# A change to a kernel

A Trainium2 kernel in Tile. Each change is traced through the code before it is run; then its result is given, and at the end why.

## The inputs

From the reference program:

~~~python
D_MODEL = 1024
BATCH = 1
SEQ = 1024
DEPTH = 1
CHUNK = 64
Q_BLOCK = 128
D_MIX = D_MODEL
SB_HEADS = 8
SB_HEAD_DIM = 64
DSA_HEADS = 8
DSA_HEAD_DIM = 64
DSA_KV_RANK = 128
IDX_HEADS = 8
IDX_DIM = 64
DSA_MAX_TOPK = 256
D_FF = 4 * D_MODEL
N_BUCKETS = 32
MAX_DISTANCE = 128
EPS = 1e-6
SB_QKV = 3 * SB_HEADS * SB_HEAD_DIM
DSA_Q = DSA_HEADS * DSA_KV_RANK
DSA_KV = DSA_KV_RANK
IDX_Q = IDX_HEADS * IDX_DIM
IDX_K = IDX_DIM
IDX_W = IDX_HEADS
D_IN_PROJ = SB_QKV + DSA_Q + DSA_KV + IDX_Q + IDX_K + IDX_W
SPLITS = [SB_QKV, SB_QKV + DSA_Q, SB_QKV + DSA_Q + DSA_KV,
          SB_QKV + DSA_Q + DSA_KV + IDX_Q, SB_QKV + DSA_Q + DSA_KV + IDX_Q + IDX_K]
kernel_name = "hybrid_stickbreak_dsa_adaln_trunk"
_drawn_inputs = setup_inputs
def setup_inputs(seed: int = 0) -> dict:
    key = jax.random.key(seed)
    ks = jax.random.split(key, 20)
    f32 = jnp.float32
    def nrm(k, shape, scale):
        return jax.random.normal(k, shape, f32) * scale
    def gain(k, shape):
        return 1.0 + 0.02 * jax.random.normal(k, shape, f32)
    return {
        "x": nrm(ks[0], (BATCH, SEQ, D_MODEL), 1.0),
        "c": nrm(ks[1], (BATCH, D_MODEL), 1.0),
        "w_mod": nrm(ks[2], (DEPTH, D_MODEL, 6 * D_MODEL), 0.5 * D_MODEL ** -0.5),
        "b_mod": nrm(ks[3], (DEPTH, 6 * D_MODEL), 0.02),
        "g_attn": gain(ks[4], (DEPTH, D_MODEL)),
        "w_in": nrm(ks[5], (DEPTH, D_MODEL, D_IN_PROJ), D_MODEL ** -0.5),
        "kv_norm_g": gain(ks[6], (DEPTH, DSA_KV_RANK)),
        "w_uv": nrm(ks[7], (DEPTH, DSA_HEADS, DSA_KV_RANK, DSA_HEAD_DIM), DSA_KV_RANK ** -0.5),
        "g_out_a": gain(ks[8], (DEPTH, SB_HEADS * SB_HEAD_DIM)),
        "g_out_b": gain(ks[9], (DEPTH, DSA_HEADS * DSA_HEAD_DIM)),
        "w_out": nrm(ks[10], (DEPTH, D_MIX, D_MODEL), D_MIX ** -0.5),
        "g_mlp": gain(ks[11], (DEPTH, D_MODEL)),
        "w_up": nrm(ks[12], (DEPTH, D_MODEL, D_FF), D_MODEL ** -0.5),
        "w_down": nrm(ks[13], (DEPTH, D_FF, D_MODEL), D_FF ** -0.5),
        "rel_bias": nrm(ks[14], (N_BUCKETS, DSA_HEADS), 0.2),
        "g_final": gain(ks[15], (D_MODEL,)),
    }
def setup_inputs(seed=0):
    import zlib
    import numpy as np
    out = dict(_drawn_inputs(seed))
    spreads = {}
    factors = {'g_attn': 5.461,
     'kv_norm_g': 8.0,
     'g_out_a': 8.0,
     'g_out_b': 8.0,
     'g_mlp': 6.756,
     'rel_bias': 5.292,
     'g_final': 2.839}
    for name, (base, spread) in spreads.items():
        noise = np.random.default_rng([zlib.crc32(name.encode()), seed]).standard_normal(out[name].shape)
        drawn = base * np.exp(spread * noise) if base else spread * noise
        out[name] = __import__('jax').numpy.asarray(drawn.astype(out[name].dtype))
    for name, factor in factors.items():
        out[name] = (out[name] * factor).astype(out[name].dtype)
    return out
~~~

## The kernel

This version passes the check below.

~~~python
from contextlib import ExitStack
import concourse.bass as bass
import concourse.tile as tile
from concourse import mybir
from concourse.masks import make_identity
from concourse._compat import with_exitstack
F32 = mybir.dt.float32
F32R = mybir.dt.float32r
BF16 = mybir.dt.bfloat16
I32 = mybir.dt.int32
AF = mybir.ActivationFunctionType
OP = mybir.AluOpType
PSUM = bass.MemoryType.PSUM
DRAM = bass.MemoryType.DRAM
P = 128
S = 1024
D = 1024
KT = 8
HD = 64
NB = 8
DFF = 4096
TOPK = 256
EPS = 1e-6
NEG = -1e30
LOW = -1e38
BIG = 3e38
C_Q, C_K, C_V, C_DQ, C_KV, C_IQ, C_IK = 0, 512, 1024, 1536, 2560, 2688, 3200
FFG = 4
DVE_BLOCKS, ACT_BLOCKS = (2, 3, 4, 5, 6), (7,)
TK0 = 2
MCD = 1
MC = {j: (j,) for j in range(8)}
DQ = [1] * 16 + [0] * 16
TK = [1, 1, 2] * 10 + [1, 1]
DBG = {}
@with_exitstack
def tile_trunk(ctx: ExitStack, tc: tile.TileContext, x, w_mod, w_in, w_uv, w_out, w_up, w_down,
               rel_bias, onehot, cT, b_modT, b_mod, g_attnT, g_mlpT, g_oT, kv_gT, g_final, out):
    nc = tc.nc
    V, A, G, T, SY = nc.vector, nc.scalar, nc.gpsimd, nc.tensor, nc.sync
    def dbg(name, ap):
        if name in DBG:
            SY.dma_start(DBG[name], ap)
    cp = ctx.enter_context(tc.tile_pool(name="const", bufs=1))
    hp = ctx.enter_context(tc.tile_pool(name="hpool", bufs=32))
    wp = ctx.enter_context(tc.tile_pool(name="wpool", bufs=2))
    dp = ctx.enter_context(tc.tile_pool(name="dram", bufs=1, space=DRAM))
    c_sb = cp.tile([P, 8], F32, name="c_sb")
    A.dma_start(c_sb, cT)
    bmT = cp.tile([P, 48], F32, name="bmT")
    A.dma_start(bmT, b_modT)
    gaT = cp.tile([P, 8], F32, name="gaT")
    A.dma_start(gaT, g_attnT)
    ident = cp.tile([P, P], F32, name="ident")
    make_identity(nc, ident)
    identb = cp.tile([P, P], BF16, name="identb")
    V.tensor_copy(identb, ident)
    ones = cp.tile([P, P], F32, name="ones")
    V.memset(ones, 1.0)
    mhalf = cp.tile([P, 1], F32, name="mhalf")
    V.memset(mhalf, -0.5)
    causal = cp.tile([P, P], BF16, name="causal")
    G.memset(causal, 0.0)
    G.affine_select(out=causal, in_=causal, compare_op=OP.is_gt, fill=NEG, base=0,
                    pattern=[[-1, P]], channel_multiplier=1)
    chunkm = cp.tile([P, P], BF16, name="chunkm")
    V.memset(chunkm, 0.0)
    V.memset(chunkm[0:64, 64:128], NEG)
    modT = cp.tile([P, 48], F32, name="modT")
    c_act = cp.tile([P, 8], F32, name="c_act")
    A.activation(c_act, c_sb, AF.Sigmoid)
    V.tensor_tensor(c_act, c_act, c_sb, op=OP.mult)
    def rstd(dst, ss, n):
        G.tensor_scalar(dst, ss, 1.0 / n, EPS, op0=OP.mult, op1=OP.add)
        G.tensor_tensor(dst, dst, mhalf[:, 0:1], op=OP.pow)
    def row_rstd(ps, cols, sqs, n, st):
        nt = sqs[0].shape[1] // P
        for j in range(nt):
            for t, sq in enumerate(sqs):
                T.matmul(cols[:, j:j + 1], sq[:, j * P:(j + 1) * P], ones[:, 0:1], start=t == 0, stop=t == len(sqs) - 1)
        V.tensor_scalar(st[:, 0:nt], cols[:, 0:nt], 1.0 / n, EPS, op0=OP.mult, op1=OP.add)
        G.tensor_tensor(st[:, 0:nt], st[:, 0:nt], mhalf[:, 0:1].to_broadcast([P, nt]), op=OP.pow)
        for j in range(nt):
            T.matmul(ps[:, j * P:(j + 1) * P], st[:, j:j + 1].to_broadcast([P, P]), ident, start=True, stop=True)
    def split(hi, lo, src, hi_eng=None, lo_eng=None):
        if hi_eng is V:
            V.tensor_copy(hi, src)
        else:
            A.activation(hi, src, AF.Copy)
        (lo_eng or V).tensor_tensor(lo, src, hi.bitcast(F32), op=OP.subtract)
    def load_split(shape, src, name, hi_tag=None, lo_tag=None, raw_tag=None, scale=None):
        hp_, ht, hb = hi_tag or (wp, "wh", 2)
        lp_, lt, lb = lo_tag or (wp, "wl", 2)
        rp_, rt, rb_ = raw_tag or (wp, "wr", 2)
        raw = rp_.tile(shape, F32, tag=rt, bufs=rb_, name=f"wr{name}")
        SY.dma_start(raw, src)
        hi = hp_.tile(shape, F32R, tag=ht, bufs=hb, name=f"wh{name}")
        lo = lp_.tile(shape, F32R, tag=lt, bufs=lb, name=f"wl{name}")
        if scale is not None:
            V.tensor_tensor(raw, raw, scale, op=OP.mult)
        A.activation(hi, raw, AF.Copy)
        G.tensor_tensor(lo, raw, hi.bitcast(F32), op=OP.subtract)
        return hi, lo
    def mm3(ps, ah, al, bh, bl, start, stop):
        T.matmul(ps, ah, bh, start=start, stop=False)
        T.matmul(ps, ah, bl, start=False, stop=False)
        T.matmul(ps, al, bh, start=False, stop=stop)
    scr = {n: dp.tile([P, S], F32, name=f"o_{n}") for n in range(8)}
    dqd = {h: dp.tile([P, S], F32, name=f"dq_{h}") for h in range(8)}
    biasd = dp.tile([8, 384], F32, name="biasd")
    x1d = dp.tile([S, D], F32, name="x1d")
    gated = {n: dp.tile([1, S], F32, name=f"gate_{n}") for n in (16, 40)}
    hTh, hTl = {}, {}
    widths = {b: P * (b + 1) for b in range(NB)}
    with ExitStack() as pctx:
        bp = pctx.enter_context(tc.tile_pool(name="bpool", bufs=1))
        pp = pctx.enter_context(tc.tile_pool(name="psb", bufs=1, space=PSUM))
        def ztile(name):
            return pp.tile([P, S], F32, tag="z", bufs=2, name=name)
        def pjtile(name):
            return pp.tile([P, 512], F32, tag="tr", bufs=3, name=name)
        def trtile(name):
            return pp.tile([P, 512], F32, tag="tr", bufs=3, name=name)
        def avtile(name):
            return pp.tile([P, 512], F32, tag="av", bufs=1, name=name)
        def big(name, dt=F32):
            return bp.tile([P, S], dt, tag="wkL", bufs=4, name=name)
        def wktile(name, n):
            if n > 512:
                return big(name)
            return bp.tile([P, 512], F32, tag="wkS", bufs=4, name=name)
        def qktile(name):
            return bp.tile([P, S], F32R, tag="qk", bufs=6, name=name)
        def kltile(name):
            return bp.tile([P, S], F32R, tag="kl", bufs=2, name=name)
        def vtile(name):
            return bp.tile([P, 2, 4, P], F32R, tag="va", bufs=5, name=name)
        def zwin(n):
            if n <= 512:
                return 0, [(0, n)]
            return 512 - n // 2, [(0, n // 2), (n // 2, n)]
        wi = w_in.rearrange("(kt p) n -> p kt n", p=P)
        def wsplit(c0, name, m=P):
            return load_split([P, KT, m], wi[:, :, c0:c0 + m], name)
        def proj(ps, w, hf, m=P, c0=0, c1=512, kts=range(KT)):
            hi, lo = w
            for kt in kts:
                mm3(ps, hi[:, kt, :m], lo[:, kt, :m], hTh[kt, hf][:, c0:c1], hTl[kt, hf][:, c0:c1],
                    kt == 0, kt == KT - 1)
        xs = []
        for tt in range(8):
            xt = big(f"x{tt}") if tt < 4 else bp.tile([P, S], F32, tag="va", bufs=5, name=f"x{tt}")
            SY.dma_start(xt, x[tt * P:(tt + 1) * P, :])
            xs.append(xt)
        w_ik = wsplit(C_IK, "ik", 72)
        w_iq = wsplit(C_IQ, "iq0")
        wm = w_mod.rearrange("(kt p) n -> p kt n", p=P)
        raws = {}
        for kt in range(KT):
            for ct in (kt, 8 + kt):
                for u in range(2):
                    raws[ct, u] = hp.tile([P, 4, P], F32, tag="h", name=f"wm{ct}_{u}")
                    SY.dma_start(raws[ct, u], wm[:, 4 * u:4 * u + 4, ct * P:(ct + 1) * P])
        xnT = {}
        for hf in range(2):
            for t4 in range(4):
                tt = hf * 4 + t4
                xt = xs[tt]
                st = bp.tile([P, 2], F32, tag="st", bufs=4, name=f"xst{tt}")
                jk = bp.tile([P, D], mybir.dt.uint8, tag="jka", bufs=1, name=f"xjk{tt}")
                A.activation(jk, xt, AF.Square, accum_out=st[:, 0:1])
                rstd(st[:, 1:2], st[:, 0:1], D)
                V.tensor_scalar(xt, xt, st[:, 1:2], None, op0=OP.mult)
            for kt in range(KT):
                ps = trtile(f"xT{hf}_{kt}")
                for t4 in range(4):
                    T.transpose(ps[:, t4 * P:(t4 + 1) * P], xs[hf * 4 + t4][:, kt * P:(kt + 1) * P], ident)
                if hf == 0:
                    xnT[kt] = qktile(f"xnT{kt}") if kt < 6 else kltile(f"xnT{kt}")
                dst = xnT[kt].bitcast(F32)[:, hf * 512:(hf + 1) * 512]
                if kt % 2:
                    A.activation(dst, ps, AF.Copy)
                else:
                    V.tensor_copy(dst, ps)
        A1 = cp.tile([P, 8], F32, name="A1")
        ikps = ztile("ikps")
        iqps = ztile("iqps")
        for kt in range(KT):
            acc = bp.tile([P, 2, P], F32, tag="wt", bufs=2, name=f"macc{kt}")
            for s_, ct in ((1, 8 + kt), (0, kt)):
                for k in range(KT):
                    r = raws[ct, k // 4][:, k % 4, :]
                    if k == 0:
                        V.tensor_scalar(acc[:, s_, :], r, c_act[:, 0:1], None, op0=OP.mult)
                    else:
                        V.scalar_tensor_tensor(acc[:, s_, :], r, c_act[:, k:k + 1], acc[:, s_, :], op0=OP.mult, op1=OP.add)
            ps = trtile(f"pm{kt}")
            for s_ in range(2):
                T.matmul(ps[:, s_:s_ + 1], acc[:, s_, :], ones[:, 0:1], start=True, stop=True)
            V.tensor_tensor(modT[:, kt:kt + 1], ps[:, 0:1], bmT[:, kt:kt + 1], op=OP.add)
            V.tensor_tensor(modT[:, 8 + kt:9 + kt], ps[:, 1:2], bmT[:, 8 + kt:9 + kt], op=OP.add)
            V.scalar_tensor_tensor(A1[:, kt:kt + 1], modT[:, 8 + kt:9 + kt], 1.0, gaT[:, kt:kt + 1],
                                   op0=OP.add, op1=OP.mult)
            for hf in range(2):
                hTh[kt, hf] = hp.tile([P, 512], F32R, tag="h", name=f"hh{kt}_{hf}")
                hTl[kt, hf] = hp.tile([P, 512], F32R, tag="h", name=f"hl{kt}_{hf}")
                src = xnT[kt].bitcast(F32)[:, hf * 512:(hf + 1) * 512]
                A.activation(hTh[kt, hf], src, AF.Identity, bias=modT[:, kt:kt + 1], scale=A1[:, kt:kt + 1])
                A.activation(src, src, AF.Identity, bias=modT[:, kt:kt + 1], scale=A1[:, kt:kt + 1])
                G.tensor_tensor(hTl[kt, hf], src, hTh[kt, hf].bitcast(F32), op=OP.subtract)
            for hf in range(2):
                proj(ikps[:72, hf * 512:(hf + 1) * 512], w_ik, hf, 72, kts=(kt,))
            for hf, c0 in ((0, 256), (1, 0)):
                proj(iqps[:, hf * 512 + c0:(hf + 1) * 512], w_iq, hf, P, c0, 512, kts=(kt,))
        dbg("hTh0", hTh[0, 0].bitcast(F32))
        kvg = cp.tile([P, 1], F32, name="kvg")
        SY.dma_start(kvg, kv_gT)
        rb = cp.tile([32, 8], F32, name="rb")
        SY.dma_start(rb, rel_bias)
        ikd = qktile("ikd")
        ikl = kltile("ikl")
        iwT = big("iwT")
        for hf in range(2):
            cs = slice(hf * 512, hf * 512 + 512)
            ps = ikps[:, cs]
            A.activation(ikd[0:64, cs], ps[0:64], AF.Copy)
            A.activation(ikd[64:128, cs], ps[0:64], AF.Copy)
            A.activation(iwT[64:72, cs], ps[64:72], AF.Copy)
            V.tensor_tensor(ikl[0:64, cs], ps[0:64], ikd[0:64, cs].bitcast(F32), op=OP.subtract)
            V.tensor_tensor(ikl[64:128, cs], ps[0:64], ikd[0:64, cs].bitcast(F32), op=OP.subtract)
        iw = cp.tile([P, NB, 8], F32, name="iw")
        ps = avtile("iwps")
        for b in range(2, NB):
            T.transpose(ps[:, b * 8:b * 8 + 8], iwT[64:72, b * P:(b + 1) * P], ident[64:72, 64:72])
        V.tensor_scalar(iw[:, 2:, :], ps[:, 16:64].rearrange("p (b j) -> p b j", j=8), 8.0 ** -0.5, None, op0=OP.mult)
        sc24 = bp.tile([P, S], F32, name="sc24")
        sc = {2: sc24[:, 0:384], 4: sc24[:, 384:1024]}
        for b in (3, 5, 6, 7):
            sc[b] = bp.tile([P, widths[b]], F32, name=f"sc{b}")
        def stack_q(ps, cs, te, to):
            A.activation(te[0:64, cs], ps[0:64], AF.Copy)
            A.activation(to[64:128, cs], ps[64:128], AF.Copy)
            V.tensor_tensor(te[64:128, cs], ps[0:64], te[0:64, cs].bitcast(F32), op=OP.subtract)
            V.tensor_tensor(to[0:64, cs], ps[64:128], to[64:128, cs].bitcast(F32), op=OP.subtract)
        def qk2(z, qs, kd, kl, par, qc, n, mask=False):
            r = slice(64 * par, 64 * par + 64)
            off, parts = zwin(n)
            for c0, c1 in parts:
                dst = z[:, off + c0:off + c1]
                last = mask and c1 == n
                T.matmul(dst, qs[:, qc], kd[:, c0:c1], start=True, stop=False)
                T.matmul(dst, qs[r, qc], kl[r, c0:c1], start=False, stop=not last)
                if last:
                    T.matmul(z[:, off + n - P:off + n], identb, causal, start=False, stop=True)
            return z[:, off:off + n]
        def mod_chunk(c):
            c0 = 2048 + 512 * c
            acc = wktile(f"m2acc{c}", 512)
            for k2 in range(4):
                raw = bp.tile([P, 2, 512], F32, tag="va", bufs=5, name=f"m2raw{c}_{k2}")
                SY.dma_start(raw, wm[:, 2 * k2:2 * k2 + 2, c0:c0 + 512])
                for u in range(2):
                    k = 2 * k2 + u
                    if k == 0:
                        V.tensor_scalar(acc, raw[:, 0, :], c_act[:, 0:1], None, op0=OP.mult)
                    else:
                        V.scalar_tensor_tensor(acc, raw[:, u, :], c_act[:, k:k + 1], acc, op0=OP.mult, op1=OP.add)
            return acc
        def mod_finish(c, acc):
            c0 = 2048 + 512 * c
            ps = pjtile(f"m2ps{c}")
            if c in (0, 1, 6, 7):
                row = wktile(f"m2row{c}", 512)[0:1, :]
                SY.dma_start(row, b_mod[None, c0:c0 + 512])
                T.matmul(ps[0:1, :], ones[:, 0:1], acc, start=True, stop=True)
                V.tensor_tensor(row, ps[0:1, :], row, op=OP.add)
                SY.dma_start(gated[16 if c < 2 else 40][:, (c % 2) * 512:(c % 2 + 1) * 512], row)
            else:
                for j in range(4):
                    T.matmul(ps[:, j:j + 1], acc[:, j * P:(j + 1) * P], ones[:, 0:1], start=True, stop=True)
                t0 = 16 + 4 * c
                V.tensor_tensor(modT[:, t0:t0 + 4], ps[:, 0:4], bmT[:, t0:t0 + 4], op=OP.add)
        mods = []
        for t in range(4):
            te = qktile(f"iqe{t}")
            to = qktile(f"iqo{t}")
            w = wsplit(C_IQ + t * P, f"iq{t}") if t else None
            for hf, c0 in ((0, 256), (1, 0)):
                if t == 0:
                    ps = iqps[:, hf * 512:(hf + 1) * 512]
                else:
                    ps = pjtile(f"iq{t}_{hf}")
                    proj(ps[:, c0:512], w, hf, P, c0, 512)
                stack_q(ps[:, c0:512], slice(hf * 512 + c0, hf * 512 + 512), te, to)
            for par, qs in ((0, te), (1, to)):
                j = 2 * t + par
                for b in range(2, NB):
                    n = widths[b]
                    z = qk2(ztile(f"iz{j}_{b}"), qs, ikd, ikl, par, slice(b * P, (b + 1) * P), n)
                    r = wktile(f"ir{j}_{b}", n)
                    A.activation(r[:, :n], z, AF.Relu, scale=0.125)
                    if j == 0:
                        V.tensor_scalar(sc[b], r[:, :n], iw[:, b, 0:1], None, op0=OP.mult)
                    else:
                        V.scalar_tensor_tensor(sc[b], r[:, :n], iw[:, b, j:j + 1], sc[b], op0=OP.mult, op1=OP.add)
                for c in MC.get(j, ()):
                    mods.append((c, mod_chunk(c)))
                while len(mods) > MCD:
                    mod_finish(*mods.pop(0))
        while mods:
            mod_finish(*mods.pop(0))
        for b in range(2, NB):
            V.memset(sc[b][0:64, widths[b] - 64:], LOW)
            dbg(f"sc{b}", sc[b])
        mk = {b: bp.tile([P, widths[b]], BF16, name=f"mk{b}") for b in range(2, NB)}
        where = {b: (0, j) for j, b in enumerate(DVE_BLOCKS)}
        where.update({b: (b, 0) for b in ACT_BLOCKS})
        thr, cnt, fb = {}, {}, {}
        for g in (0,) + ACT_BLOCKS:
            k = 1 if g else len(DVE_BLOCKS)
            thr[g] = cp.tile([P, k], I32, name=f"thr{g}")
            cnt[g] = cp.tile([P, k], F32, name=f"cnt{g}")
            fb[g] = cp.tile([P, k], I32, name=f"fb{g}")
            V.memset(thr[g], 0)
        def thr_of(b):
            g, j = where[b]
            return thr[g].bitcast(F32)[:, j:j + 1], cnt[g][:, j:j + 1]
        def count(b, op):
            t, c = thr_of(b)
            jk = bp.tile([P, S], mybir.dt.uint8, tag="jk", bufs=1, name=f"tk_jk{b}")
            V.tensor_scalar(jk[:, :widths[b]], sc[b], t, 0.5 - TOPK, op0=op, op1=OP.add, accum_out=c)
        def topk_step(i):
            for g in (0,) + ACT_BLOCKS:
                if g == 0:
                    for b in DVE_BLOCKS:
                        count(b, OP.is_ge)
                    V.tensor_scalar(fb[g], cnt[g].bitcast(I32), 31, i if i < 31 else 0, op1=OP.logical_shift_left,
                                    op0=OP.logical_shift_right if i < 31 else OP.arith_shift_right)
                    first = 1 << 30
                else:
                    jk = bp.tile([P, S], mybir.dt.uint8, tag="jka", bufs=1, name=f"tk_jka{g}")
                    A.activation(jk[:, :widths[g]], sc[g], AF.Sign, bias=thr[g].bitcast(F32), accum_out=cnt[g])
                    V.tensor_scalar(fb[g], cnt[g], 2 * TOPK - 1.5 - widths[g], 2.0 ** i if i < 31 else -1.0,
                                    op0=OP.is_lt, op1=OP.mult)
                    first = (1 << 30) | (-1 << 31)
                if i == 31:
                    V.tensor_scalar(thr[g], fb[g], 0, first, op0=OP.arith_shift_right, op1=OP.bitwise_xor)
                    continue
                V.scalar_tensor_tensor(thr[g], fb[g], (1 << i) >> 1, thr[g], op0=OP.bitwise_or, op1=OP.bitwise_xor)
        def topk_mask(b):
            n = widths[b]
            t, c = thr_of(b)
            eq = wktile(f"eq{b}", n)[:, :n]
            cs = wktile(f"cs{b}", n)[:, :n]
            if b in ACT_BLOCKS:
                V.tensor_scalar(t, t, -1.0, None, op0=OP.mult)
                nx = cp.tile([P, 2], F32, name=f"nx{b}")
                V.tensor_scalar(eq, sc[b], t, BIG, op0=OP.is_le, op1=OP.mult)
                V.tensor_tensor_reduce(cs, sc[b], eq, 1.0, BIG, OP.add, OP.min, nx[:, 0:1])
                jk = bp.tile([P, S], mybir.dt.uint8, tag="jk", bufs=1, name=f"tk_jn{b}")
                V.tensor_scalar(jk[:, :n], sc[b], nx[:, 0:1], 0.5 - TOPK, op0=OP.is_ge, op1=OP.add, accum_out=c)
                V.tensor_scalar(nx[:, 1:2], c, 0.0, None, op0=OP.is_gt)
                V.copy_predicated(t, nx[:, 1:2].bitcast(I32), nx[:, 0:1])
            count(b, OP.is_gt)
            V.tensor_scalar(c, c, -1.0, 0.5, op0=OP.mult, op1=OP.add)
            V.tensor_scalar(eq, sc[b], t, None, op0=OP.is_equal)
            V.tensor_tensor_scan(cs, eq, eq, 0.0, op0=OP.add, op1=OP.bypass)
            V.scalar_tensor_tensor(cs, cs, c, eq, op0=OP.is_le, op1=OP.mult)
            V.scalar_tensor_tensor(cs, sc[b], t, cs, op0=OP.is_gt, op1=OP.add)
            V.tensor_scalar(mk[b], cs, -1.0, -NEG, op0=OP.add, op1=OP.mult)
            dbg(f"mk{b}", mk[b])
        va = {}
        def v_split(vt, ps):
            pv = ps.rearrange("p (u h d) -> p u h d", u=2, h=4)
            A.activation(vt[:, :, :, 0:64], pv, AF.Copy)
            V.tensor_tensor(vt[:, :, :, 64:128], pv, vt[:, :, :, 0:64].bitcast(F32), op=OP.subtract)
        def v_group(g):
            c0 = C_V + g * 256
            ws = [load_split([P, 4, 256], wi[:, 4 * k2:4 * k2 + 4, c0:c0 + 256], f"v{g}_{k2}") for k2 in range(2)]
            for t2 in range(4):
                vt = vtile(f"va{g}_{t2}")
                ps = pjtile(f"v{g}_{t2}")
                for u in range(2):
                    tt = 2 * t2 + u
                    hf, t0 = tt // 4, (tt % 4) * P
                    for kt in range(KT):
                        hi, lo = ws[kt // 4]
                        mm3(ps[:, u * 256:(u + 1) * 256], hTh[kt, hf][:, t0:t0 + P], hTl[kt, hf][:, t0:t0 + P],
                            hi[:, kt % 4, :], lo[:, kt % 4, :], kt == 0, kt == KT - 1)
                v_split(vt, ps)
                va[g, t2] = vt
        def av_pair(i, w0, w1, vs, hh, ot, par, nm):
            ps = avtile(f"av{nm}_{i}")
            nk = 2 * i + 2
            for k0 in range(0, nk, 2):
                tr = trtile(f"tr{nm}_{i}_{k0}")
                last = k0 + 1 == nk - 1
                for u in range(2):
                    kt = k0 + u
                    half = last and u == 1
                    if not half:
                        T.transpose(tr[:, u * 256:u * 256 + P], w0[:, kt * P:(kt + 1) * P], ident)
                    o = u * 256 + (0 if half else P)
                    T.transpose(tr[:, o:o + P], w1[:, kt * P:(kt + 1) * P], ident)
                n = 384 if last else 512
                wt = bp.tile([P, 2, 512], F32R, tag="wt", bufs=2, name=f"wt{nm}_{i}_{k0}")
                A.activation(wt[:, 0, :n], tr[:, :n], AF.Copy)
                V.tensor_tensor(wt[:, 1, :n], tr[:, :n], wt[:, 0, :n].bitcast(F32), op=OP.subtract)
                for u in range(2):
                    kt = k0 + u
                    half = last and u == 1
                    dst = ps[:, P:256] if half else ps[:, 0:256]
                    vv = vs[kt // 2][:, kt % 2, hh, :]
                    for l in range(2):
                        rhs = wt[:, l, 256:384] if half else wt[:, l, u * 256:(u + 1) * 256]
                        T.matmul(dst, vv, rhs, start=kt == 0 and l == 0, stop=half and l == 1)
            tmp = bp.tile([64, 256], F32, tag="ot2", bufs=2, name=f"tm{nm}_{i}")
            A.activation(tmp, ps[64:128, 0:256], AF.Copy)
            V.tensor_tensor(ot[64 * par:64 * par + 64, i * 256:(i + 1) * 256], ps[0:64, 0:256], tmp, op=OP.add)
        def sb_project(pr):
            r = {}
            def start_q():
                r["w"] = wsplit(C_Q + pr * P, f"q{pr}")
                r["qe"], r["qo"] = qktile(f"qe{pr}"), qktile(f"qo{pr}")
            def half_q(hf):
                ps = pjtile(f"q{pr}_{hf}")
                proj(ps, r["w"], hf)
                stack_q(ps, slice(hf * 512, hf * 512 + 512), r["qe"], r["qo"])
            def start_k():
                r["w"] = wsplit(C_K + pr * P, f"k{pr}")
                r["ke"], r["ko"], r["kl"] = qktile(f"ke{pr}"), qktile(f"ko{pr}"), kltile(f"kl{pr}")
            def half_k(hf):
                ke, ko, kl = r["ke"], r["ko"], r["kl"]
                cs = slice(hf * 512, hf * 512 + 512)
                ps = pjtile(f"k{pr}_{hf}")
                proj(ps, r["w"], hf)
                for p0 in (0, 64):
                    A.activation(ke[p0:p0 + 64, cs], ps[0:64], AF.Copy)
                    A.activation(ko[p0:p0 + 64, cs], ps[64:128], AF.Copy)
                V.tensor_tensor(kl[0:64, cs], ps[0:64], ke[0:64, cs].bitcast(F32), op=OP.subtract)
                V.tensor_tensor(kl[64:128, cs], ps[64:128], ko[64:128, cs].bitcast(F32), op=OP.subtract)
            steps = [lambda: (start_q(), half_q(0)), lambda: half_q(1), None, None,
                     lambda: (start_k(), half_k(0)), lambda: half_k(1)]
            return r, steps
        def sb_weights(h, i, r):
            par = h % 2
            q, k = (r["qo"], r["ko"]) if par else (r["qe"], r["ke"])
            ws = []
            for b in (2 * i, 2 * i + 1):
                n = widths[b]
                z = qk2(ztile(f"sz{h}_{b}"), q, k, r["kl"], par, slice(b * P, (b + 1) * P), n, True)
                be = wktile(f"be{h}_{b}", n)
                m = wktile(f"m{h}_{b}", n)
                A.activation(m[:, :n], z, AF.Sigmoid, scale=-0.125)
                A.activation(be[:, :n], z, AF.Sigmoid, scale=0.125)
                V.tensor_tensor_scan(m[:, :n][:, ::-1], m[:, :n][:, ::-1], m[:, :n][:, ::-1], 1.0,
                                     op0=OP.mult, op1=OP.bypass)
                G.tensor_tensor(be[:, :n - 1], be[:, :n - 1], m[:, 1:n], op=OP.mult)
                ws.append(be)
            return ws
        kv = {}
        def kv_start():
            kv["w"] = wsplit(C_KV, "kv")
            kv["h"] = bp.tile([P, S], F32R, tag="sc24", name="kvh")
            kv["l"] = bp.tile([P, S], F32R, tag="sc7", name="kvl")
        def kv_half(hf):
            cs = slice(hf * 512, hf * 512 + 512)
            ps = pjtile(f"kv{hf}")
            proj(ps, kv["w"], hf)
            sq = wktile(f"kvsq{hf}", 512)
            kf = wktile(f"kvf{hf}", 512)
            A.activation(sq, ps, AF.Square)
            A.activation(kf, ps, AF.Copy)
            st = bp.tile([P, 4], F32, tag="st", bufs=4, name=f"kvst{hf}")
            rs = pjtile(f"kvrs{hf}")
            row_rstd(rs, avtile(f"kvss{hf}"), [sq], P, st)
            V.scalar_tensor_tensor(kf, kf, kvg[:, 0:1], rs, op0=OP.mult, op1=OP.mult)
            split(kv["h"][:, cs], kv["l"][:, cs], kf, A, G)
        def bias_table():
            oh = wktile("oh", 512)
            SY.dma_start(oh[0:32, 0:384], onehot)
            ps = avtile("bias")
            T.matmul(ps[0:8, 0:384], rb, oh[0:32, 0:384], start=True, stop=True)
            fb8 = wktile("fb8", 512)
            V.tensor_copy(fb8[0:8, 0:384], ps[0:8, 0:384])
            SY.dma_start(biasd, fb8[0:8, 0:384])
        vb = {}
        def vb_group(g):
            hi, lo = load_split([P, 4, 64], w_uv[4 * g:4 * g + 4].rearrange("h r d -> r h d"), f"u{g}")
            hi2, lo2 = hi.rearrange("p h d -> p (h d)"), lo.rearrange("p h d -> p (h d)")
            for t2 in range(4):
                vt = vtile(f"vb{g}_{t2}")
                ps = pjtile(f"vb{g}_{t2}")
                for u in range(2):
                    cs = slice((2 * t2 + u) * P, (2 * t2 + u + 1) * P)
                    mm3(ps[:, u * 256:(u + 1) * 256], kv["h"][:, cs], kv["l"][:, cs], hi2, lo2, True, True)
                v_split(vt, ps)
                vb[g, t2] = vt
        nbs = {}
        dqw = {}
        def dq_half(h, hf):
            if hf == 0:
                dqw[h] = wsplit(C_DQ + h * P, f"dq{h}")
            ps = pjtile(f"dq{h}_{hf}")
            proj(ps, dqw[h], hf)
            f = wktile(f"dqf{h}_{hf}", 512)
            A.activation(f, ps, AF.Copy, scale=P ** -0.5)
            SY.dma_start(dqd[h][:, hf * 512:(hf + 1) * 512], f)
        def ds_load(h):
            r = {}
            r["ql"] = qktile(f"dql{h}")
            raw = bp.tile([P, S], F32, tag="qk", bufs=6, name=f"dqr{h}")
            SY.dma_start(raw, dqd[h])
            r["qh"] = qktile(f"dqh{h}")
            split(r["qh"], r["ql"], raw, A, G)
            if h % 2 == 0:
                nb = bp.tile([P, 2, 256], F32, tag="sc6" if h % 4 else "sc5", name=f"nb{h}")
                src = bass.AP(tensor=biasd.tensor, offset=biasd[h:h + 1, 0:1].offset, ap=[[1, P], [384, 2], [1, 256]])
                SY.dma_start(nb, src)
                nbs[h], nbs[h + 1] = nb[:, 0, ::-1], nb[:, 1, ::-1]
            r["nb"] = nbs[h]
            return r
        def ds_weights(h, i, r):
            qh, ql, nb = r["qh"], r["ql"], r["nb"]
            near2 = bp.tile([P, 2, 256], F32, tag="wkS", bufs=4, name=f"nr{h}_{i}")
            ws = []
            for u in range(2):
                b = 2 * i + u
                n = widths[b]
                zt = ztile(f"dz{h}_{b}")
                qc = slice(b * P, (b + 1) * P)
                off, parts = zwin(n)
                for c0, c1 in parts:
                    mm3(zt[:, off + c0:off + c1], qh[:, qc], ql[:, qc], kv["h"][:, c0:c1], kv["l"][:, c0:c1], True, True)
                z = zt[:, off:off + n]
                nf = max(0, n - 256)
                nn = n - nf
                near = near2[:, u, :]
                if b == 0:
                    G.tensor_tensor(near[:, :P], nb[:, P:], chunkm, op=OP.add)
                elif b == 1:
                    G.tensor_copy(near[:, :P], nb[:, :P])
                    G.tensor_tensor(near[:, P:], nb[:, P:], chunkm, op=OP.add)
                else:
                    G.tensor_tensor(near, nb, mk[b][:, nf:], op=OP.add)
                st = bp.tile([P, 4], F32, tag="st", bufs=4, name=f"dst{h}_{b}")
                l = wktile(f"dl{h}_{b}", n)[:, :n]
                V.tensor_tensor_reduce(l[:, nf:], z[:, nf:], near[:, :nn], -1.0, 3e38, OP.add, OP.min, st[:, 0:1])
                mx = st[:, 0:1]
                if nf:
                    V.tensor_tensor_reduce(l[:, :nf], z[:, :nf], mk[b][:, :nf], -1.0, mx, OP.add, OP.min, st[:, 1:2])
                    mx = st[:, 1:2]
                A.activation(l, l, AF.Exp, bias=mx, scale=-1.0, accum_out=st[:, 2:3])
                V.reciprocal(st[:, 3:4], st[:, 2:3])
                V.tensor_scalar(l, l, st[:, 3:4], None, op0=OP.mult)
                ws.append(l)
            return ws
        def ds_finish(h, i, ws):
            ot = ots[4 + h // 2]
            av_pair(i, ws[0], ws[1], [vb[h // 4, t] for t in range(4)], h % 4, ot, h % 2, f"d{h}")
            if h % 2 and h < 7 and i == order[-1]:
                SY.dma_start(scr[4 + h // 2], ot)
                dbg(f"ob{h // 2}", ot)
        order = (3, 1, 2, 0)
        r, steps = sb_project(0)
        v_group(0)
        for s_ in steps:
            if s_:
                s_()
        tk = iter([lambda i=i: topk_step(i) for i in range(31, -1, -1)] + [lambda b=b: topk_mask(b) for b in range(2, NB)])
        def topk_some(n):
            for _ in range(n):
                s_ = next(tk, None)
                if s_:
                    s_()
        topk_some(TK0)
        dqi = iter(range(16))
        bias_table()
        cur = {0: r}
        ots = {}
        pending = None
        def sb_finish(h, i, ws):
            av_pair(i, ws[0], ws[1], [va[h // 4, t] for t in range(4)], h % 4, ots[h // 2], h % 2, f"s{h}")
            if h % 2 and i == order[-1]:
                SY.dma_start(scr[h // 2], ots[h // 2])
                dbg(f"oa{h // 2}", ots[h // 2])
        for pr in range(4):
            cur[pr + 1], steps = sb_project(pr + 1) if pr < 3 else (None, [None] * 6)
            ots[pr] = bp.tile([P, S], F32, tag="ot", bufs=1, name=f"ota{pr}")
            k = 0
            for h in (2 * pr, 2 * pr + 1):
                for i in order:
                    ws = sb_weights(h, i, cur[pr])
                    if pending:
                        sb_finish(*pending)
                    pending = (h, i, ws)
                    if pr == 2 and k == 0:
                        v_group(1)
                    topk_some(TK[8 * pr + k])
                    if k < 6 and steps[k]:
                        steps[k]()
                    for _ in range(DQ[8 * pr + k]):
                        n_ = next(dqi)
                        dq_half(n_ // 2, n_ % 2)
                    if pr == 3 and k in (2, 4):
                        if k == 2:
                            kv_start()
                        kv_half(k // 4)
                    k += 1
        sb_finish(*pending)
        topk_some(99)
        oh_, ol_ = {}, {}
        def htile(name, dt=F32R):
            return hp.tile([P, 512], dt, tag="h", name=name)
        def norm_cols(cols, sqs, n):
            for j in range(n):
                for t, sq in enumerate(sqs):
                    T.matmul(cols[:, j:j + 1], sq[:, j * P:(j + 1) * P], ones[:, 0:1], start=t == 0, stop=t == len(sqs) - 1)
        of_ = {}
        def load_o(kt, hf):
            of_[kt, hf] = htile(f"of{kt}_{hf}", F32)
            SY.dma_start(of_[kt, hf], scr[kt][:, hf * 512:(hf + 1) * 512])
        def norm_a(hf):
            sqs = []
            for kt in range(4):
                load_o(kt, hf)
                sqs.append(htile(f"sqa{kt}_{hf}", F32))
                A.activation(sqs[kt], of_[kt, hf], AF.Square)
            rs = pjtile(f"rsa{hf}")
            st = bp.tile([P, 4], F32, tag="st", bufs=4, name=f"nst{hf}")
            row_rstd(rs, pjtile(f"ssa{hf}"), sqs, 512, st)
            for kt in range(4):
                raw = of_[kt, hf]
                V.scalar_tensor_tensor(raw, raw, goT[:, kt:kt + 1], rs, op0=OP.mult, op1=OP.mult)
                oh_[kt, hf], ol_[kt, hf] = htile(f"oh{kt}_{hf}"), htile(f"ol{kt}_{hf}")
                split(oh_[kt, hf], ol_[kt, hf], raw, A, G)
        sqb = {}
        def part_b(kt, hf):
            load_o(kt, hf)
            sq = htile(f"sqb{kt}_{hf}", F32)
            A.activation(sq, of_[kt, hf], AF.Square)
            if hf in sqb:
                G.tensor_tensor(sqb[hf], sqb[hf], sq, op=OP.add)
            else:
                sqb[hf] = sq
        def norm_b(i):
            hf, c0 = i // 2, (i % 2) * 256
            ts = slice(c0, c0 + 256)
            sq = bp.tile([P, 256], F32, tag="ot2", bufs=2, name=f"sq7_{i}")
            o7 = ots[7][:, i * 256:(i + 1) * 256]
            A.activation(sq, o7, AF.Square)
            rs = pjtile(f"rsb{i}")
            st = bp.tile([P, 4], F32, tag="st", bufs=4, name=f"nstb{i}")
            row_rstd(rs[:, 0:256], rs[:, 508:512], [sqb[hf][:, ts], sq], 512, st)
            for kt in range(4, 8):
                raw = o7 if kt == 7 else of_[kt, hf][:, ts]
                V.scalar_tensor_tensor(raw, raw, goT[:, kt:kt + 1], rs[:, 0:256], op0=OP.mult, op1=OP.mult)
                if (kt, hf) not in oh_:
                    oh_[kt, hf], ol_[kt, hf] = htile(f"oh{kt}_{hf}"), htile(f"ol{kt}_{hf}")
                split(oh_[kt, hf][:, ts], ol_[kt, hf][:, ts], raw, A, G)
        wo = {}
        def wo_load(kt):
            va_, qk_ = (bp, "va", 5), (bp, "qk", 6)
            hi_tag = {0: (wp, "wh", 2), 7: (bp, "sc24", 1)}.get(kt, qk_ if kt < 4 else va_)
            lo_tag = {0: (wp, "wl", 2), 6: (bp, "wt", 2), 7: (bp, "sc7", 1)}.get(kt, qk_ if kt < 4 else va_)
            wo[kt] = load_split([P, D], w_out[kt * P:(kt + 1) * P, :], f"o{kt}", hi_tag, lo_tag, (bp, "kl", 2), gate0)
        h2h, h2l = {}, {}
        def out_tile(tt):
            hf, c0 = tt // 4, (tt % 4) * P
            z = ztile(f"wo{tt}")
            xt = big(f"xr{tt}")
            SY.dma_start(xt, x[tt * P:(tt + 1) * P, :])
            for kt in range(KT):
                hi, lo = wo[kt]
                for ch in range(2):
                    cs = slice(ch * 512, ch * 512 + 512)
                    mm3(z[:, cs], oh_[kt, hf][:, c0:c0 + P], ol_[kt, hf][:, c0:c0 + P], hi[:, cs], lo[:, cs],
                        kt == 0, kt == KT - 1)
            V.tensor_tensor(xt, z, xt, op=OP.add)
            SY.dma_start(x1d[tt * P:(tt + 1) * P, :], xt)
            dbg(f"x1_{tt}", xt)
            st = bp.tile([P, 4], F32, tag="st", bufs=4, name=f"h2st{tt}")
            jk = bp.tile([P, D], mybir.dt.uint8, tag="jka", bufs=1, name=f"x1jk{tt}")
            A.activation(jk, xt, AF.Square, accum_out=st[:, 0:1])
            rstd(st[:, 1:2], st[:, 0:1], D)
            V.tensor_scalar(xt, xt, st[:, 1:2], None, op0=OP.mult)
            return xt
        def h2_pair(i, xs):
            hf, c0 = i // 2, (i % 2) * 256
            ts = slice(c0, c0 + 256)
            for k2 in range(4):
                ps = trtile(f"x2T{i}_{k2}")
                full = wktile(f"h2f{i}_{k2}", 512)
                for u in range(2):
                    kt = 2 * k2 + u
                    for t in range(2):
                        T.transpose(ps[:, u * 256 + t * P:u * 256 + (t + 1) * P], xs[t][:, kt * P:(kt + 1) * P], ident)
                for u in range(2):
                    kt = 2 * k2 + u
                    if (kt, hf) not in h2h:
                        h2h[kt, hf], h2l[kt, hf] = htile(f"h2h{kt}_{hf}"), htile(f"h2l{kt}_{hf}")
                    f = full[:, u * 256:(u + 1) * 256]
                    A.activation(f, ps[:, u * 256:(u + 1) * 256], AF.Identity, bias=modT[:, 24 + kt:25 + kt],
                                 scale=A2[:, kt:kt + 1])
                    split(h2h[kt, hf][:, ts], h2l[kt, hf][:, ts], f, V, G if u else V)
        vb_group(0)
        r = ds_load(0)
        gmT = cp.tile([P, 8], F32, name="gmT")
        SY.dma_start(gmT, g_mlpT)
        goT = cp.tile([P, 8], F32, name="goT")
        SY.dma_start(goT, g_oT)
        A2 = cp.tile([P, 8], F32, name="A2")
        V.scalar_tensor_tensor(A2, modT[:, 32:40], 1.0, gmT, op0=OP.add, op1=OP.mult)
        gate0 = kltile("gate0").bitcast(F32)
        SY.dma_start(gate0, gated[16].to_broadcast([P, D]))
        pending = None
        for h in range(8):
            nxt = ds_load(h + 1) if h < 7 else None
            if h % 2 == 0:
                ots[4 + h // 2] = bp.tile([P, S], F32, tag="ot", bufs=1, name=f"otb{h}")
            for k, i in enumerate(order if h < 7 else (3, 2, 1, 0)):
                ws = ds_weights(h, i, r)
                if pending:
                    ds_finish(*pending)
                    if pending[0] == 7:
                        norm_b(pending[1])
                pending = (h, i, ws)
                if h == 4 and k == 0:
                    vb_group(1)
                if h in (1, 2) and k == 2:
                    norm_a(h - 1)
                if h in (3, 5, 7) and k < 2:
                    if h < 7 or True:
                        part_b({3: 4, 5: 5, 7: 6}[h], 1 - k)
                if h == 6 and k in (1, 2):
                    wo_load(k - 1)
                if h == 7 and k == 0:
                    wo_load(2)
            r = nxt
        ds_finish(*pending)
        norm_b(0)
        for kt in range(3, 8):
            wo_load(kt)
        prev = None
        for i in (3, 2, 1, 0):
            xs = [out_tile(2 * i), out_tile(2 * i + 1)]
            if prev:
                h2_pair(*prev)
            prev = (i, xs)
        h2_pair(*prev)
    with ExitStack() as pctx:
        gp = pctx.enter_context(tc.tile_pool(name="gpool", bufs=1, reuse_waits="tile"))
        pp = pctx.enter_context(tc.tile_pool(name="psc", bufs=1, space=PSUM, reuse_waits="tile"))
        def ptile(name):
            return pp.tile([P, 512], F32, tag="p1", bufs=4, name=name)
        x1 = {}
        gate3 = gp.tile([P, D], F32, tag="gate", bufs=1, name="gate3")
        SY.dma_start(gate3, gated[40].to_broadcast([P, D]))
        wu = w_up.rearrange("(kt p) n -> p kt n", p=P)
        gfin = gp.tile([P, D], F32, tag="gate", bufs=1, name="gfin")
        SY.dma_start(gfin, g_final[None, :].to_broadcast([P, D]))
        NG = DFF // P // FFG
        for fg in range(NG):
            uh, ul, wdh, wdl = {}, {}, {}, {}
            for f in range(FFG):
                ft = fg * FFG + f
                wuh, wul = load_split([P, KT, P], wu[:, :, ft * P:(ft + 1) * P], f"up{ft}")
                uh[f] = gp.tile([P, S], F32R, tag="g4", bufs=16, name=f"uh{ft}")
                ul[f] = gp.tile([P, S], F32R, tag="g4", bufs=16, name=f"ul{ft}")
                for hf in (1, 0):
                    cs = slice(hf * 512, hf * 512 + 512)
                    ps = ptile(f"up{ft}_{hf}")
                    for kt in range(KT):
                        mm3(ps, wuh[:, kt, :], wul[:, kt, :], h2h[kt, hf], h2l[kt, hf], kt == 0, kt == KT - 1)
                    r = gp.tile([P, 512], F32, tag="sq", bufs=2, name=f"r{ft}_{hf}")
                    A.activation(r, ps, AF.Relu)
                    V.scalar_tensor_tensor(r, ps, 0.0, r, op0=OP.max, op1=OP.mult)
                    split(uh[f][:, cs], ul[f][:, cs], r)
                wdh[f], wdl[f] = load_split([P, D], w_down[ft * P:(ft + 1) * P, :], f"d{ft}",
                                            (gp, "g4", 16), (gp, "g4", 16), (gp, "wr", 2), gate3)
            for tt in (4, 5, 6, 7, 0, 1, 2, 3):
                if fg == 0:
                    x1[tt] = gp.tile([P, D], F32, name=f"x1_{tt}")
                    SY.dma_start(x1[tt], x1d[tt * P:(tt + 1) * P, :])
                for ch in range(2):
                    cs = slice(ch * 512, ch * 512 + 512)
                    ps = pp.tile([P, 512], F32, tag="p2", bufs=4, name=f"dn{fg}_{tt}_{ch}")
                    for f in range(FFG):
                        c0 = tt * P
                        mm3(ps, uh[f][:, c0:c0 + P], ul[f][:, c0:c0 + P], wdh[f][:, cs], wdl[f][:, cs],
                            f == 0, f == FFG - 1)
                    V.tensor_tensor(x1[tt][:, cs], ps, x1[tt][:, cs], op=OP.add)
                if fg == NG - 1:
                    st = gp.tile([P, 2], F32, tag="st2", bufs=4, name=f"fst{tt}")
                    y = gp.tile([P, D], F32, tag="wr", bufs=2, name=f"y{tt}")
                    A.activation(y, x1[tt], AF.Square, accum_out=st[:, 0:1])
                    rstd(st[:, 1:2], st[:, 0:1], D)
                    V.scalar_tensor_tensor(y, x1[tt], st[:, 1:2], gfin, op0=OP.mult, op1=OP.mult)
                    SY.dma_start(out[tt * P:(tt + 1) * P, :], y)
def _onehot():
    import math
    import numpy as np
    rel = 127 - np.arange(384, dtype=np.int64)
    n = np.abs(rel)
    nf = np.maximum(n, 8).astype(np.float32)
    large = 8 + (np.log(nf / np.float32(8)) / np.float32(math.log(16.0)) * np.float32(8)).astype(np.int32)
    bucket = np.where(rel > 0, 16, 0) + np.where(n < 8, n, np.minimum(large, 15))
    m = (np.arange(32)[:, None] == bucket[None, :]).astype(np.float32)
    m[15] -= 1.0
    return m
def _layouts(i):
    import numpy as np
    cols = lambda a: np.asarray(a).reshape(-1, 128).T
    return {
        "x": np.asarray(i["x"])[0], "w_mod": np.asarray(i["w_mod"])[0], "w_in": np.asarray(i["w_in"])[0],
        "w_uv": np.asarray(i["w_uv"])[0], "w_out": np.asarray(i["w_out"])[0], "w_up": np.asarray(i["w_up"])[0],
        "w_down": np.asarray(i["w_down"])[0], "rel_bias": np.asarray(i["rel_bias"]), "onehot": _onehot(),
        "cT": cols(i["c"]), "b_modT": cols(i["b_mod"]), "b_mod": np.asarray(i["b_mod"])[0],
        "g_attnT": cols(i["g_attn"]), "g_mlpT": cols(i["g_mlp"]),
        "g_oT": np.concatenate([cols(i["g_out_a"]), cols(i["g_out_b"])], axis=1),
        "kv_gT": cols(i["kv_norm_g"]), "g_final": np.asarray(i["g_final"]),
    }
def kernel(**inputs):
    import numpy as _np
    import concourse.bacc as _bacc
    import concourse.tile as _tile
    from concourse import mybir as _mybir
    from concourse.bass_utils import run_bass_kernel_spmd as _run
    nc = _bacc.Bacc("TRN2", target_bir_lowering=False, num_devices=1)
    arrays, args = {}, {}
    for name, a in _layouts(inputs).items():
        a = _np.ascontiguousarray(a)
        arrays[f"in_{name}_dram"] = a
        args[name] = nc.dram_tensor(f"in_{name}_dram", a.shape, _mybir.dt.from_np(a.dtype), kind="ExternalInput").ap()
    o = nc.dram_tensor("out_0_dram", (S, D), _mybir.dt.float32, kind="ExternalOutput").ap()
    with _tile.TileContext(nc, schedule_with_timeline_sim=True) as tc:
        tile_trunk(tc, out=o, **args)
    r = _run(nc, [arrays], core_ids=[0])
    return r.results[0]["out_0_dram"].reshape(1, S, D)
~~~

## The check

Each version is built for the chip and then run in the instruction-level simulator with its race detector on. The run must end, and the outputs must be finite and agree with the reference within bounds. A version can fail by a data race, a semaphore race, a deadlock, NaN or inf, wrong values, a read of memory that it has not written, or a refusal by the build. The simulator fills memory that was never written with NaN and refuses most reads of bytes that still belong to an earlier tile. Tile gives a tile its slot at its first write; tiles of one tag take their slots in the order in which the code first writes them, while other ready work may be reordered; a deadlock over slots is found when the kernel is built.

## Change 1, to the kernel above

~~~diff
--- before.py
+++ after.py
@@ -28,8 +28,9 @@
 FFG = 4
 DVE_BLOCKS, ACT_BLOCKS = (2, 3, 4, 5, 6), (7,)
 TK0 = 2
-MCD = 1
-MC = {j: (j,) for j in range(8)}
+MCD = 2
+PS_ACT, PS_POOL = (), ()
+MC = {0: (0, 1), 1: (2, 3), 2: (4, 5), 3: (6, 7)}
 DQ = [1] * 16 + [0] * 16
 TK = [1, 1, 2] * 10 + [1, 1]
 DBG = {}
@@ -55,7 +56,7 @@
     make_identity(nc, ident)
     identb = cp.tile([P, P], BF16, name="identb")
     V.tensor_copy(identb, ident)
-    ones = cp.tile([P, P], F32, name="ones")
+    ones = cp.tile([P, 1], F32, name="ones")
     V.memset(ones, 1.0)
     mhalf = cp.tile([P, 1], F32, name="mhalf")
     V.memset(mhalf, -0.5)
@@ -124,7 +125,7 @@
         def avtile(name):
             return pp.tile([P, 512], F32, tag="av", bufs=1, name=name)
         def big(name, dt=F32):
-            return bp.tile([P, S], dt, tag="wkL", bufs=4, name=name)
+            return bp.tile([P, S], dt, tag="wkL", bufs=3, name=name)
         def wktile(name, n):
             if n > 512:
                 return big(name)
@@ -552,7 +553,12 @@
                     mx = st[:, 1:2]
                 A.activation(l, l, AF.Exp, bias=mx, scale=-1.0, accum_out=st[:, 2:3])
                 V.reciprocal(st[:, 3:4], st[:, 2:3])
-                V.tensor_scalar(l, l, st[:, 3:4], None, op0=OP.mult)
+                if b in PS_ACT:
+                    A.activation(l, l, AF.Copy, scale=st[:, 3:4])
+                elif b in PS_POOL:
+                    G.tensor_scalar(l, l, st[:, 3:4], None, op0=OP.mult)
+                else:
+                    V.tensor_scalar(l, l, st[:, 3:4], None, op0=OP.mult)
                 ws.append(l)
             return ws
         def ds_finish(h, i, ws):
~~~

### Trace

**Step 1. The diff, hunk by hunk.**
- Hunk 1: `MCD` goes from 1 to 2. `MC` issues two `mod_chunk` calls for each of j = 0..3 in place of one for each of j = 0..7. `PS_ACT` and `PS_POOL` are new, both empty. This touches `acc` and `row` (tag `wkS`, 4 slots), `raw` (tag `va`, 5 slots) and `ps` (tag `tr`, 3 slots).
- Hunk 2: `ones` changes shape from `[P, P]` to `[P, 1]`.
- Hunk 3: `big` (tag `wkL`, `[P, S]`) goes from 4 slots to 3. Its users are `x0..x3`, `iwT`, every `wktile` with n > 512, and `xr{tt}`.
- Hunk 4: the softmax scaling in `ds_weights` is split into three branches on `b`.

**Step 2. Hunks 2 and 4.** Every read of `ones` is `ones[:, 0:1]`: in `row_rstd`, `norm_cols`, the `pm{kt}` matmuls and both branches of `mod_finish`. `V.memset(ones, 1.0)` writes that column first. With both tuples empty, `b in PS_ACT` and `b in PS_POOL` are false for every b, and the `else` branch emits the old instruction. Neither hunk alters a read.

**Step 3. Hunk 1, tag `wkS` in the indexer loop.** Can the held accumulators fill all 4 slots? For b = 2 and 3, n is 384 and 512, so `ir{j}_{b}` is a `wkS` tile, written by the Relu and read by one Vector instruction. For b = 4..7, n is 640 to 1024 and the tile goes to `wkL`. The rows exist for `c in (0, 1, 6, 7)`.
- j = 0: `ir0_2`, `ir0_3` pass. `m2acc0`, `m2acc1` are written. `len(mods)` is 2, so nothing finishes.
- j = 1: two slots are held and the two `ir` tiles use the other two. `m2acc2`, `m2acc3` are written, which makes four held. `len(mods)` is 4, so `mod_finish(0, acc0)` runs.

That call contains:

`row = wktile(f"m2row{c}", 512)[0:1, :]`
`SY.dma_start(row, b_mod[None, c0:c0 + 512])`
`T.matmul(ps[0:1, :], ones[:, 0:1], acc, start=True, stop=True)`

`m2row0` is a fifth `wkS` tile, first written after `m2acc0..3`. Does its slot depend on itself? The last reader of `m2acc0` is the matmul, whose operands are `ones`, `acc` and `ps`; it does not read `row`. The matmul is written after the DMA but runs on TensorE, while the DMA sits on the Sync queue, and ready work may be reordered. The matmul frees `m2acc0` and `m2row0` takes that slot. `m2row1` takes the slot of `m2acc1` the same way.
- j = 2: `m2acc2`, `m2acc3` are held; the rows leave after their store to `gated[16]`. `m2acc4`, `m2acc5` bring the count to four. Finishing 2 and 3 takes the `else` branch and needs no row.
- j = 3: `m2acc6`, `m2acc7` join 4 and 5, which then finish.
- j = 4..7: 6 and 7 stay held, with two slots left for the `ir` tiles. The closing `while mods` finishes both with room for the rows.

All eight chunks are still issued once and finished once, so `modT[:, 24:40]` and both `gated` rows are written before their readers. The tag is tight at j = 1 but has no cycle.

**Step 4. Hunk 3, the first users of `wkL`.** The load loop is:

`xt = big(f"x{tt}") if tt < 4 else bp.tile([P, S], F32, tag="va", bufs=5, ...)`
`SY.dma_start(xt, x[tt * P:(tt + 1) * P, :])`

`x0`, `x1`, `x2` take the three slots. `x3` needs one of them released, which happens after the last reader of `x0`, `x1` or `x2`. Those readers are in:

`for kt in range(KT):`
`    ps = trtile(f"xT{hf}_{kt}")`
`    for t4 in range(4): T.transpose(ps[:, t4 * P:(t4 + 1) * P], xs[hf * 4 + t4][:, kt * P:(kt + 1) * P], ident)`

Each of `x0..x2` is read once per kt, the last time at kt = 7 into `xT0_7`. Can the transposes of `x0` run ahead to kt = 7 without `x3`?

**Step 5. The `tr` slots for hf = 0.** `trtile` has `bufs=3`, and `xT0_0..xT0_7` are the first tiles of the tag, first written in that order.
- kt = 0: `xT0_0` takes slot 1. Columns 0:384 come from `x0..x2`; columns 384:512 need `x3`. The reader is `V.tensor_copy(dst, ps)`, over all 512 columns, so it waits for the transpose of `x3`.
- kt = 1: `xT0_1` takes slot 2, with `A.activation(dst, ps, AF.Copy)` over the whole tile, in the same state.
- kt = 2: `xT0_2` takes slot 3, in the same state.
- kt = 3: no slot is free until one of the three copies runs.
- kt = 7: `xT0_7` stands behind kt = 3..6 and never gets a slot.

The chain closes. The DMA into `x3` waits for a release of `x0`, `x1` or `x2`. That release waits for a transpose into `xT0_7`. `xT0_7` waits for a `tr` slot. Each held `tr` slot waits for its evacuation copy, and each copy waits for the transpose of `x3`, which waits for the DMA. Reordering of ready work cannot break it: at most three of the eight PSUM tiles can be open, and each needs `x3` to close. The constant 4 in the passing code matches `tt < 4` exactly, all four tiles being live together.

**Step 6. The remaining users of `wkL`.**
- `iwT` is freed after its six transposes, and each `ir` tile lives for two instructions. Three slots serve these.
- `sb_weights` with i = 3 (b = 6, 7; n = 896, 1024) writes `m6`, `be6`, `m7`, `be7`. `m6` is freed after the GpSimd multiply, leaving `be6`, `m7`, `be7`, which is three. With `order = (3, 1, 2, 0)` the next pair is on `wkS`, so large pairs do not stack.
- `ds_weights` at h = 7 uses order (3, 2, 1, 0): `dl7_6`, `dl7_7` are pending while `dl7_4`, `dl7_5` are written. `dl7_5` waits for `ds_finish` of pair 3, which does not read it, so this depends on reordering.
- `out_tile`: `xr6`, `xr7` are held while `xr4`, `xr5` are written. `xr5` waits for `h2_pair(3, ...)`, which reads only the earlier two.

These places are tighter than before and all come after step 5. SBUF use falls by about 4.5 KiB per partition, so space is no concern.

**Step 7. Weighing.** Hunks 2 and 4 are neutral, and hunk 1 closes because the finishing matmul does not read `row`. The cycle between the three `wkL` slots and the three `tr` slots in the input transposes holds on every schedule and lies at the very start of the kernel, ahead of the merely tight places in steps 3 and 6. The forecast is a deadlock over slots, found when the kernel is built.

Verdict before the run: it deadlocks (chance of passing: 2 in 100).

### Result

The version deadlocked.

~~~text
DeadlockException: Deadlock detected!
Tile x3_127 (needed by I-128, InstDMACopy from kernel.py::154) is waiting for a slot of tag 'wkL' of pool 'bpool' (bufs=3); all of that tag's slots are held by x0_121, x1_123, x2_125.
Tile xT0_3_258 (needed by I-259, InstMatmult from kernel.py::178) is waiting for a slot of tag 'tr' of pool 'psb' (bufs=3); all of that tag's slots are held by xT0_0_237, xT0_1_244, xT0_2_251.
Tile m2raw0_1_818 (needed by I-819, InstDMACopy from kernel.py::262) is waiting for a slot of tag 'va' of pool 'bpool' (bufs=5); all of that tag's slots are held by m2raw0_0_814, x4_129, x5_131, x6_133, x7_135.
Tile wriq3_1339 (needed by I-1340, InstDMACopy from kernel.py::97) is waiting for a slot of tag 'wr' of pool 'wpool' (bufs=2); all of that tag's slots are held by wriq1_939, wriq2_1185.
Tile macc2_458 (needed by I-459, InstTensorScalarPtr from kernel.py::195) is waiting for a slot of tag 'wt' of pool 'bpool' (bufs=2); all of that tag's slots are held by macc0_368, macc1_413.
Tile whiq1_941 (needed by I-943, InstActivation from kernel.py::102) is waiting for a slot of tag 'wh' of pool 'wpool' (bufs=2); all of that tag's slots are held by whik_139, whiq0_145.
If the tiles on a line above must be live at the same time, raise bufs= for their tag or give some of them another tag.
  line 842, in kernel: with _tile.TileContext(nc, schedule_with_timeline_sim=True) as tc:
~~~

## Trying a fix

Step 5 found this fault: the first line is `x3` behind `x0`, `x1`, `x2` on three `wkL` slots, the second `xT0_3` behind `xT0_0..xT0_2` on `tr`. `x3` needs a slot outside `wkL`; `va` has five, and `x4..x7` use four.

~~~diff
--- before.py
+++ after.py
@@ -151,5 +151,5 @@
         xs = []
         for tt in range(8):
-            xt = big(f"x{tt}") if tt < 4 else bp.tile([P, S], F32, tag="va", bufs=5, name=f"x{tt}")
+            xt = big(f"x{tt}") if tt < 3 else bp.tile([P, S], F32, tag="va", bufs=5, name=f"x{tt}")
             SY.dma_start(xt, x[tt * P:(tt + 1) * P, :])
             xs.append(xt)
~~~

`x0..x2` fill `wkL` and `x3..x7` fill `va`, so all eight loads start without a release. `m2raw0_0` now waits for `x3`, which the first transposes free. SBUF is unchanged. The risk is in later `wkL` users with four tiles wanted, such as `cs4` and `cs6` in `topk_mask`, `dl7_5`, `xr5`. Each waits for transposes that do not read it, and `wo5` can finish its matmuls before `xr5` exists. A pass is likely. Chance of passing: 85 in 100.

The patched version passed the check.

The run confirms that the cycle is gone and that the four changed hunks pass together with `wkL` at three slots; the patched version was not run on a chip. It does not test each hunk alone. The patch cures the fault and keeps the whole change. It gives up the fifth `va` slot, which `m2raw0_0` could take early and which now waits for an x tile. The code shows no other place to mend.

## Why change 1 failed

The deciding rule comes from the check's slot rules and the message's last hint: tiles of one tag that must be live together need as many slots. The count of four comes from `if tt < 4`. Before the change `bufs=4` protected these loops, since all four tiles could load before any `tr` tile had to close.

On a chip. The build stops while the instructions are being ordered, so no program exists and nothing reaches a chip.

The trace in hindsight. Step 5 decided the case.

Step 3 rested on reordering to free `m2acc0` for `m2row0`; the patched version keeps `MCD = 2` and the new `MC` and passes, so the tag `wkS` closes no cycle there. The tight places of step 6 (`dl7_5`, `xr5` with three `wkL` slots) were built and run in the patched version as well, and hold. Step 6 left out `eq{b}` and `cs{b}` of `topk_mask`, which are `wkL` tiles for b = 4..7; the forecast of the fix named `cs4` and `cs6`, and the pass covers them too.

To carry over. When `bufs` of a tag is lowered, count the tiles of that tag that must be live together, for instance because they feed one consumer tile, and check whether an early tile's last reader needs a slot of another tag whose holders wait on the tile left without a slot.
